# A change to a kernel

A Trainium2 kernel in raw Bass. Each change is traced through the code before it is run; then its result is given, and at the end why.

## The inputs

From the reference program:

~~~python
D_MODEL = 1024
BATCH = 1
SEQ = 4096
DEPTH = 1
DEC_BATCH = 8
DEC_SEQ = 16
PAST_LEN = 1024
CHUNK = 64
HEAD_DIM = 64
H_A = 8
KVH_A = 2
G_A = H_A // KVH_A
WINDOW = 128
WIN_CHUNKS = WINDOW // CHUNK
H_B = 8
KVH_B = 2
G_B = H_B // KVH_B
H_IDX = 4
D_IDX = 64
TOPK_MAX = 256
Q_BLOCK = 128
N_BUCKETS = 32
MAX_DIST = 128
H_TOT = H_A + H_B
D_A = H_A * HEAD_DIM
D_B = H_B * HEAD_DIM
D_MIX = D_A + D_B
EPS = 1e-6
SPLIT_SIZES = (D_A, KVH_A * HEAD_DIM, KVH_A * HEAD_DIM, D_A,
               D_B, KVH_B * HEAD_DIM, KVH_B * HEAD_DIM, D_B,
               H_IDX * D_IDX, D_IDX, H_IDX)
N_IN = sum(SPLIT_SIZES)
SPLIT_POINTS = tuple(int(c) for c in np.cumsum(SPLIT_SIZES)[:-1])
kernel_name = 'hybrid_stream_swa_sink_dsa_step'
_drawn_inputs = setup_inputs
def setup_inputs(seed: int = 0) -> dict:
    key = jax.random.key(seed)
    ks = jax.random.split(key, 16)
    f = jnp.float32
    w_win = min(WINDOW, PAST_LEN)
    return {
        'x_prompt': jax.random.normal(ks[0], (BATCH, SEQ, D_MODEL), f),
        'x_sample': jax.random.normal(ks[1], (DEC_BATCH, DEC_SEQ, D_MODEL), f),
        'cache_a_k': jax.random.normal(ks[2], (DEPTH, DEC_BATCH, w_win, KVH_A, HEAD_DIM), f),
        'cache_a_v': jax.random.normal(ks[3], (DEPTH, DEC_BATCH, w_win, KVH_A, HEAD_DIM), f),
        'cache_b_k': jax.random.normal(ks[4], (DEPTH, DEC_BATCH, PAST_LEN, KVH_B, HEAD_DIM), f),
        'cache_b_v': jax.random.normal(ks[5], (DEPTH, DEC_BATCH, PAST_LEN, KVH_B, HEAD_DIM), f),
        'cache_b_kidx': jax.random.normal(ks[6], (DEPTH, DEC_BATCH, PAST_LEN, D_IDX), f),
        'norm_g': 1.0 + 0.02 * jax.random.normal(ks[7], (DEPTH, D_MODEL), f),
        'w_in': jax.random.normal(ks[8], (DEPTH, D_MODEL, N_IN), f) * D_MODEL ** -0.5,
        'q_norm_a': 1.0 + 0.02 * jax.random.normal(ks[9], (DEPTH, HEAD_DIM), f),
        'k_norm_a': 1.0 + 0.02 * jax.random.normal(ks[10], (DEPTH, HEAD_DIM), f),
        'q_norm_b': 1.0 + 0.02 * jax.random.normal(ks[11], (DEPTH, HEAD_DIM), f),
        'k_norm_b': 1.0 + 0.02 * jax.random.normal(ks[12], (DEPTH, HEAD_DIM), f),
        'sink_a': 0.5 * jax.random.normal(ks[13], (DEPTH, H_A), f),
        'rel_bias': 0.5 * jax.random.normal(ks[14], (N_BUCKETS, H_TOT), f),
        'w_out': jax.random.normal(ks[15], (DEPTH, D_MIX, D_MODEL), f) * D_MIX ** -0.5,
    }
def setup_inputs(seed=0):
    import zlib
    import numpy as np
    out = dict(_drawn_inputs(seed))
    spreads = {}
    factors = {'norm_g': 2.834, 'q_norm_a': 8.0, 'q_norm_b': 8.0, 'k_norm_b': 3.133, 'sink_a': 64.0}
    for name, (base, spread) in spreads.items():
        noise = np.random.default_rng([zlib.crc32(name.encode()), seed]).standard_normal(out[name].shape)
        drawn = base * np.exp(spread * noise) if base else spread * noise
        out[name] = jnp.asarray(drawn.astype(out[name].dtype))
    for name, factor in factors.items():
        out[name] = (out[name] * factor).astype(out[name].dtype)
    return out
~~~

## The kernel

This version passes the check below. Parts that the changes do not touch are left out, as marked.

~~~python
from contextlib import ExitStack
import numpy as np
import concourse.bass as bass
from concourse import mybir
F32 = mybir.dt.float32
F32R = mybir.dt.float32r
BF16 = mybir.dt.bfloat16
I32 = mybir.dt.int32
ALU = mybir.AluOpType
ACT = mybir.ActivationFunctionType
AX = mybir.AxisListType
P = 128
D_MODEL = 1024
KC = D_MODEL // P
SEQ = 4096
BATCHES = 8
# ... lines 17 to 19 left out
HD = 64
HEADS = 8
KVH = 2
GROUP = HEADS // KVH
IDX_HEADS = 4
WINDOW = 128
TOPK = 256
BUCKETS = 32
EPS = 1e-6
N_IN = 2884
TILES = SEQ // P
SAMPLE = TILES
STEP = 512
NEAR = 2 * P
# ... lines 34 to 36 left out
WIDE = FAR_MAX + NEAR
T_COLS = 10 * P
# ... lines 39 to 41 left out
QI, KI, WI = 2560, 2816, 2880
# ... lines 43 to 55 left out
    eng.nop(nofuse=True)
class Steps:
    def __init__(self, eng, sem):
        self.eng, self.sem, self.n, self.shift = eng, sem, 0, 0
# ... lines 60 to 63 left out
def build(nc, x_prompt, x_sample, cache_a_k, cache_a_v, cache_b_k, cache_b_v, cache_b_kidx,
# ... lines 65 to 68 left out
    def scratch(name, shape, dt=F32):
        return nc.dram_tensor(name, shape, dt, kind="Internal").ap()
    qk_t = scratch("qk_t", (TILES + 1, P, T_COLS))
    gates = scratch("gates", (TILES + 1, P, D_MODEL))
    values = scratch("values", (TILES + 1, P, 3 * P))
    chosen = scratch("chosen", (TILES + 1, P, WIDE), BF16)
    qi_new = scratch("qi_new", (HD, IDX_HEADS * P))
# ... lines 76 to 87 stand in the diff
COLS = {"qa": (0, 512), "qb": (512, 1024), "kv": (1024, 1536), "idx": (1536, 1860), "ga": (1860, 2372), "gb": (2372, 2884)}
PK, PV, PQI, PKI = 1024, 1280, 1536, 2048
N_PROJ = 2176
# ... lines 91 to 96 stand in the diff
        if t >= 1:
            order += [("k", t - 1), ("qa", t - 1), ("qb", t - 1)]
# ... lines 99 to 104 left out
def units(u):
    width = (u + 1) * P
# ... lines 107 to 128 left out
def test_us(a):
    return (1.25 if a % 2 == 0 else 0.85) + 0.0011 * (a + 1) * P
def close_us(a):
    return (3.0 if a % 2 == 0 else 2.0) + (0.0078 if a % 2 == 0 else 0.0066) * (a + 1) * P
# ... lines 133 to 137 left out
def dve_us(t, slot):
    return 3.4 * (slot == 6) + 1.2 * (slot == 11) if t <= TILES else 0.0
def step_us(t):
# ... lines 141 to 148 stand in the diff
def us_at(t, slot):
    return STEP_START[t] + STEP_US[t] * slot / SLOTS
# ... lines 151 to 157 stand in the diff
            n += 1
        clock = max(clock, ready)
        for i in range(TESTS):
            while us_at(*divmod(n, SLOTS)) <= clock:
                clock += load(*divmod(n, SLOTS))
                n += 1
            while waiting and waiting[0][0] <= clock:
                clock += waiting.pop(0)[1]
            times[a, i] = clock
            clock += test_us(a)
        if first == 3:
            clock += close_us(a)
        ends[a] = clock
    return times, ends
# ... lines 172 to 178 stand in the diff
            FOUND_AT[_a] = min(FOUND_AT[_a], DVE_AT[_a + 1, TESTS - 1])
    MASK_AT[_a] = max(FOUND_AT[_a] + close_us(_a) if _a % 2 == 0 else DVE_END[_a], MASK_AT.get(_a - 1, 0.0) + 0.1) + 1.0
FAR_AWAY = 1e9
class Ticks:
    def __init__(self, eng, sem):
        self.eng, self.sem, self.n = eng, sem, 0
    def __call__(self, ins):
        ins.then_inc(self.sem, 1)
# ... lines 187 to 193 stand in the diff
        def sb(name, shape, dt=F32):
            return ctx.enter_context(nc.sbuf_tensor(name, shape, dt))
        def sem(name):
            return ctx.enter_context(nc.semaphore(name))
# ... lines 198 to 209 left out
        mask = sb("mask1", [P, SEQ], BF16)
# ... lines 211 to 261 left out
        s_sum = sem("score_ready")
        s_found = sem("act_found")
        s_taken = sem("act_found_taken")
        s_fin = sem("score_used")
# ... lines 266 to 271 stand in the diff
        xt = nc.dram_tensor("x_transposed", (LATER, P, D_MODEL), F32, kind="Internal").ap()
        block = ctx.enter_context(nc.Block())
        def row_of(a):
            return score[a % 3][:, 0:(a + 1) * P]
        @block.sync
        def _(sp):
            ringed = [0]
            sp.dma_start(ident[:, :], eye).then_inc(s_const, 16)
# ... lines 280 to 283 left out
            for i in range(4):
                for c in range(KC):
                    if i == 0:
                        for v in range(2):
                            to = w[:, c, PK + 2 * v * P:PK + 2 * (v + 1) * P].rearrange("p (a n) -> p a n", a=2)
# ... lines 289 to 291 left out
                    if i == 1:
                        for a, v in ((0, 0), (0, 1), (1, 0), (1, 1)):
                            to = w[:, c, a * STEP:(a + 1) * STEP].rearrange("p (g v d) -> p g v d", v=KVH, d=HD)[:, :, v]
# ... lines 295 to 297 left out
                    if i == 2:
                        to, of = w[:, c, 1536:1860], src[c, :, QI:N_IN]
                    else:
                        to = w[:, c, 1860:N_IN].rearrange("p (a n) -> p a n", a=2)
# ... lines 302 to 317 left out
            def store_chosen(t):
                c, k = divmod(t - 2, 4)
                far, near = (c + 1) * STEP, (t - 1) * P
                sp.wait_ge(s_mask, t - 1)
                sp.dma_start(chosen[t, :, 0:near], mask[:, 0:near]).then_inc(s_ch, 16)
# ... lines 323 to 329 stand in the diff
            for t in range(TILES + 2):
                if t >= 1:
                    chosen_until(us_at(t, 1))
                    sp.wait_ge(s_tc, PIECE["k", t - 1] + 1)
                    from_ring(qk_t[t - 1, :, 2 * STEP:2 * STEP + 2 * P], P, 2 * P)
# ... lines 335 to 387 left out
                if t >= LATER:
                    sp.wait_ge(s_ev, PROJ["gb", t] + 1)
                    from_ring(gates[t, :, STEP:2 * STEP])
                if e is not None:
                    sp.wait_ge(s_ev, PROJ["gb", e] + 1)
                    from_ring(gates[e, :, STEP:2 * STEP])
                if t == TILES:
# ... lines 395 to 407 stand in the diff
            def piece_bank(name, t):
# ... lines 409 to 416 left out
            def transpose_x(half, t):
                to = piece_bank(f"x{half}", t)
# ... lines 419 to 423 left out
            def transpose_q(a, t):
                to = piece_bank("qb" if a else "qa", t)
# ... lines 426 to 429 left out
            def transpose_k(t):
                to = piece_bank("k", t)
# ... lines 432 to 435 left out
            def transpose_indexer(t):
                to = piece_bank("iq", t)
# ... lines 438 to 441 left out
                to = piece_bank("ik", t)
# ... lines 443 to 495 left out
        def _(act):
# ... lines 497 to 619 left out
            def then(*args, **kw):
                act.wait_ge(s_act, tick.n)
                return tick(act.activation(*args, **kw))
            def search(a):
# ... lines 624 to 651 left out
                for h in (64, 32, 16, 8, 4, 2, 1):
# ... lines 653 to 658 left out
                    to = a_cand[:, n % 2:n % 2 + 1]
# ... lines 660 to 664 left out
                base = a_small[:, 1:2]
# ... lines 666 to 670 left out
                to = a_cand[:, n % 2:n % 2 + 1]
# ... lines 672 to 674 left out
                for i in range(1, 24):
                    test(c)
                    if i < 23:
                        to = a_cand[:, n % 2:n % 2 + 1]
# ... lines 679 to 681 left out
                assert tested[0] == TESTS - 1
                then(low, one, ACT.Relu, scale=-1.0)
                if a // 2 >= 3:
                    act.wait_ge(s_taken, a // 2 - 2)
# ... lines 686 to 692 stand in the diff
        def _(pool):
            tick = Ticks(pool, s_pool)
            pool.memset(power[:, :], -0.5)
            for i, v in enumerate((0.5, 2.0 ** -64, 2.0 ** -32, 2.0 ** -16,
# ... lines 697 to 721 left out
            def add_scores(u, slot):
                last = len(units(u)) - 1
                for j, (c, n) in enumerate(units(u)):
                    if unit_slot(u, j) != slot:
                        continue
                    to = row_of(u)[:, c:c + n]
# ... lines 728 to 755 left out
        def _(dve):
# ... lines 757 to 781 left out
            def choose(a, known):
                width = (a + 1) * P
                row, tie, to = row_of(a), ties[:, 0:width], mask[:, 0:width]
# ... lines 785 to 800 left out
            def choose_act(a):
                row = row_of(a)
# ... lines 803 to 805 left out
                dve.wait_ge(s_dve, n)
                n = tick(dve.scalar_tensor_tensor(low, found[:, 0:1], found[:, 2:3], step, ALU.mult, ALU.add))
                dve.wait_ge(s_dve, n)
                n = tick(dve.tensor_scalar(ties[:, 0:(a + 1) * P], row, low, 0.0, ALU.is_gt, ALU.add, accum_out=over))
                dve.wait_ge(s_dve, n)
                tick(dve.tensor_scalar(more, over, float(TOPK), None, ALU.is_ge))
                n = tick(dve.tensor_scalar(step, over, float(TOPK), found[:, 1:2], ALU.is_ge, ALU.mult))
                dve.wait_ge(s_dve, n)
                n = tick(dve.tensor_tensor(value, low, step, ALU.subtract))
                tick(dve.tensor_scalar(left, over, -1.0, float(TOPK), ALU.mult, ALU.add))
                dve.wait_ge(s_dve, tick.n)
                dve.nop(nofuse=True).then_inc(s_taken, 1)
                choose(a, value)
            def background():
# ... lines 820 to 826 stand in the diff
                        if slot == 6 and t <= TILES:
                            yield us_at(t, slot)
                            sum_heads(t)
                        if slot == 11 and t < TILES:
                            yield us_at(t, slot)
# ... lines 832 to 838 stand in the diff
            ahead = [next(work)]
            def advance(until):
                while ahead[0] <= until:
                    ahead[0] = next(work, FAR_AWAY)
            def search(a):
                width = (a + 1) * P
                row = row_of(a)
                advance(DVE_AT[a, 0])
                n = tick(dve.memset(cand[:, 0:1], 0))
                dve.wait_ge(s_sum, a - 1)
                for i in range(TESTS):
                    b = 31 - i
                    c, to = cand[:, i % 2:i % 2 + 1], cand[:, (i + 1) % 2:(i + 1) % 2 + 1]
                    dve.wait_ge(s_dve, tick.n)
                    n = tick(dve.tensor_scalar(ties[:, 0:width], row, c.bitcast(F32), 0.0, ALU.is_ge, ALU.add, accum_out=counts[:, i:i + 1]))
                    advance(DVE_AT[a, min(i + 1, TESTS - 1)])
                    dve.wait_ge(s_dve, n)
# ... lines 856 to 858 left out
                    dve.wait_ge(s_dve, n)
                    n = tick(dve.tensor_scalar(to, flag[:, :], flip, c, ALU.bitwise_xor, ALU.bitwise_xor))
                tick(dve.scalar_tensor_tensor(counts[:, :], counts[:, :], float(TOPK), counts[:, :], ALU.is_lt, ALU.mult))
                dve.wait_ge(s_dve, tick.n)
                n = tick(dve.tensor_reduce(over, counts[:, :], AX.X, ALU.max))
                dve.wait_ge(s_dve, n)
                n = tick(dve.tensor_scalar(left, over, -1.0, float(TOPK), ALU.mult, ALU.add))
# ... lines 866 to 872 stand in the diff
def top_keys(nc, dve, step, score, picks, ties, bits, stat, weights, s_cand, s_cnt, act_share):
    found, cand, bit, flag = (bits[:, i:i + 1] for i in range(4))
    sign, rank, need, counted = (stat[:, i:i + 1] for i in range(4))
    over, least, value, left = (stat[:, i:i + 1] for i in (5, 6, 7, 10))
    act_cand, act_sum, limit = stat[:, 8:9], stat[:, 9:10], stat[:, 11:12]
    for i in range(31):
        step(dve.memset(weights[:, i:i + 1], float(1 << (30 - i))))
    def choose(width, start, picks_free):
        cols = act_share(width)
        mine = width - cols
        row, junk = score[:, 0:width], ties[:, 0:width]
        step(dve.tensor_scalar(junk, row, 0.0, 0.0, ALU.is_ge, ALU.add, accum_out=counted))
# ... lines 885 to 904 left out
        low = found.bitcast(F32)
        step(dve.tensor_scalar(junk, row, low, 0.0, ALU.is_gt, ALU.add, accum_out=over))
# ... lines 907 to 925 left out
N_JOBS = 6 * TILES
# ... lines 927 to 932 left out
def n_steps(n):
    t, k = divmod(n, 6)
    return 2 if k < 2 else -(-(t + 1) // 4)
# ... lines 936 to 948 left out
    width = (t + 1) * P
# ... lines 950 to 952 left out
    far, parts = (t + 1) * P - near_of(t), []
# ... lines 954 to 994 left out
def units_through(n):
    return max(at for (kind, m, j), at in UNIT.items() if kind == "score" and m <= n) + 1
def mixed_by(t, b):
    return UNIT["gate", t, b] + 1
STEP_AT = {_s: _i for _i, _s in enumerate((_n, _g) for _n in range(N_JOBS) for _g in range(n_steps(_n)))}
def exp_pieces(n):
# ... lines 1001 to 1004 left out
    width = (t + 1) * P
# ... lines 1006 to 1023 left out
EXP_AT = {}
for _s in ["first"] + list(STEP_AT):
# ... lines 1026 to 1036 stand in the diff
        def sem(name):
# ... lines 1038 to 1044 stand in the diff
        qb = [sb(f"qb_{i}", [P, GROUP, P]) for i in range(2)]
        ka = sb("ka", [P, 2, P])
        va = [sb(f"va_{i}", [P, 2, P]) for i in range(2)]
        mask = [sb(f"mask_{i}", [P, SEQ], BF16) for i in range(2)]
# ... lines 1049 to 1054 stand in the diff
        sink = sb("sink", [P, HEADS])
        bias_in = sb("bias_in", [BUCKETS, 2 * HEADS])
        hot_in = sb("hot_in", [BUCKETS, 383])
        ramp_sb = sb("ramp_sb", [2 * HEADS, 383])
        far_bias = sb("far_bias", [P, HEADS])
        part_a = sb("part_a", [P, GROUP])
        part = sb("part", [P, 2, 2, 10])
# ... lines 1062 to 1085 left out
        s_m = [sem(f"mask_loaded_{i}") for i in range(2)]
# ... lines 1087 to 1089 left out
        s_used = sem("scores_used")
# ... lines 1091 to 1099 left out
        s_gc = sem("gate_copied")
# ... lines 1101 to 1106 stand in the diff
            sp.dma_start(ident[:, :], eye).then_inc(s_c, 16)
            sp.dma_start(bias_in[:, :], rel_bias).then_inc(s_c, 16)
            sp.dma_start(hot_in[:, :], one_hot).then_inc(s_c, 16)
            sp.dma_start(sink[:, :], bass.AP(sink_a.tensor, 0, [[0, P], [1, HEADS]])).then_inc(s_c, 16)
            sp.dma_start(far_bias[:, :], bass.AP(rel_bias.tensor, 15 * 2 * HEADS + HEADS, [[0, P], [1, HEADS]])).then_inc(s_c, 16)
            def load_keys(i):
                many = PART // P
                sp.dma_start(kT[:, i * PART:(i + 1) * PART].rearrange("p (o n) -> p o n", n=P),
                             qk_t[i * many:(i + 1) * many, :, 9 * P:10 * P].rearrange("o p n -> p o n")).then_inc(s_kraw[i], 16)
            def load_part(i):
                many = PART // P
                sp.dma_start(v[:, i * many:(i + 1) * many, :],
                             values[i * many:(i + 1) * many, :, P:2 * P].rearrange("o p n -> p o n")).then_inc(s_v[i], 16)
            def load_qa(t):
# ... lines 1121 to 1125 left out
                else:
                    sp.dma_start(ka[:, 1, :], qk_t[0, :, 8 * P:9 * P]).then_inc(s_ka, 16)
            def load_q(t):
                if t >= 2:
                    sp.wait_ge(s_unit, units_through(6 * t - 7))
                sp.dma_start(qb[t % 2][:, :, :], qk_t[t, :, 4 * P:8 * P].rearrange("p (g n) -> p g n", g=GROUP)).then_inc(s_qb[t % 2], 16)
            def load_values(t):
                if t >= 2:
                    sp.wait_ge(s_pv, STEP_AT[6 * t - 11, 1] + 1)
                if t:
                    sp.dma_start(va[t % 2][:, :, :], values[t - 1:t + 1, :, 0:P].rearrange("o p n -> p o n")).then_inc(s_va, 16)
                else:
                    sp.dma_start(va[0][:, 1, :], values[0, :, 0:P]).then_inc(s_va, 16)
            def load_mask(t):
                c = (t - 2) // 4
# ... lines 1141 to 1146 stand in the diff
            load_q(0)
            load_keys(0)
            load_values(0)
            sp.wait_ge(s_rampc, 1)
            sp.dma_start(ramp[:, :, 0:RAMP - 1].rearrange("i h n -> h i n"),
                         ramp_sb[:, :].unsqueeze(1).to_broadcast([2 * HEADS, P, RAMP - 1])).then_inc(s_ramps, 16)
            sp.wait_ge(s_ramps, 16)
            for a in range(2):
                sp.dma_start(table[:, a, :, :], bass.AP(ramp.tensor, a * HEADS * RAMP + 127,
                                                        [[2 * HEADS * RAMP - 1, P], [RAMP, HEADS], [1, NEAR]])).then_inc(s_tab, 16)
# ... lines 1157 to 1160 left out
            sp.dma_start(gate[:, :], gates[0]).then_inc(s_gate, 16)
            for i in range(1, PARTS):
                load_keys(i)
# ... lines 1164 to 1172 stand in the diff
                if t >= 1 and t + 1 < TILES:
                    load_qa(t + 1)
                    load_values(t + 1)
                    load_mask(t + 1)
                    load_q(t + 1)
                sp.wait_ge(s_used, mixed_by(t, 0))
                sp.dma_start(mixed[t, :, 0:STEP], mixT[0][:, :]).then_inc(s_store[0], 16)
                if t + 1 < TILES:
                    sp.wait_ge(s_gp, 2 * t + 2)
                    sp.dma_start(gate[:, :], gates[t + 1]).then_inc(s_gate, 16)
            sp.wait_ge(s_store[0], 16 * TILES)
            sp.wait_ge(s_store[1], 16 * TILES)
# ... lines 1185 to 1190 stand in the diff
                    pool.wait_ge(s_m[t % 2], 32 * (t // 2))
# ... lines 1192 to 1200 stand in the diff
            pe.wait_ge(s_c, 16 * 5)
            pe.matmul(bank[0:2 * HEADS, 0:383], bias_in[:, :], hot_in[:, :], start=True, stop=True).then_inc(s_ramp, 1)
            pe.wait_ge(s_rampc, 1)
            def score(n, j):
# ... lines 1205 to 1207 left out
                if at >= 2:
                    pe.wait_ge(s_used, at - 1)
                s = slots[at % 2]
                if k < 2:
# ... lines 1212 to 1214 left out
                    for i in range(2):
                        for vh in range(KVH):
                            half = slice(vh * HD, (vh + 1) * HD)
# ... lines 1218 to 1223 left out
                for c0 in range(0, w, 2 * P):
                    m = min(2 * P, w - c0)
                    for h in range(2):
                        vh, g = divmod(b_head(k, h), GROUP)
                        half = slice(vh * HD, (vh + 1) * HD)
# ... lines 1229 to 1282 left out
            for n in range(N_JOBS):
                for g in range(n_steps(n)):
# ... lines 1285 to 1287 left out
                    last = (n, g)
# ... lines 1289 to 1296 left out
        def _(act):
            def exponential(kind, n, i):
# ... lines 1299 to 1304 left out
                if k < 2:
# ... lines 1306 to 1309 left out
                    out, bias = a_sums[:, h:h + 1], top_a[:, k, i:i + 1]
                else:
# ... lines 1312 to 1315 left out
                    out, bias = b_sums[:, t % 2, b_head(k, h), i // 2:i // 2 + 1], top[:, k % 2, h:h + 1]
                act.activation(at, at, ACT.Exp, bias=bias, accum_out=out).then_inc(s_exp, 1)
            def copy_gate(t, b):
                at = UNIT["gate", t, b]
                act.wait_ge(s_unit, at + 1)
# ... lines 1321 to 1326 stand in the diff
                for g in range(n_steps(n)):
                    at = STEP_AT[n, g]
# ... lines 1329 to 1332 left out
                    act.activation(pT[0][at % 2][:, 0:cols], t_bank[0][:, 0:cols], ACT.Copy).then_inc(s_c0, 1)
                    for x in PLAN[n, g]:
                        exponential(*x)
# ... lines 1336 to 1341 stand in the diff
            tick = Ticks(dve, s_dve)
            tick(dve.memset(mask[0][:, 0:P], 0.0))
            tick(dve.memset(mask[1][:, 0:NEAR], 0.0))
            dve.wait_ge(s_dve, tick.n)
            tick(dve.memset(mask[0][0:CHUNK, P - CHUNK:P], NEG))
            tick(dve.memset(mask[1][0:CHUNK, NEAR - CHUNK:NEAR], NEG))
            dve.wait_ge(s_dve, tick.n)
            dve.nop(nofuse=True).then_inc(s_zero, 1)
            dve.wait_ge(s_ramp, 1)
            dve.tensor_copy(ramp_sb[:, :], bank[0:2 * HEADS, 0:383]).then_inc(s_rampc, 1)
# ... lines 1352 to 1358 left out
            def use(n, j):
# ... lines 1360 to 1363 left out
                if k < 2:
# ... lines 1365 to 1372 left out
                    dve.wait_ge(s_dve, m)
                    m = tick(dve.tensor_tensor(part_a[:, :].rearrange("p (v g) -> p v g", v=KVH), part_a[:, :].rearrange("p (v g) -> p v g", v=KVH),
                                               sink[:, :].rearrange("p (v g) -> p v g", v=KVH)[:, :, 2 * k:2 * k + 2], ALU.max))
                    dve.wait_ge(s_dve, m)
                    if t:
                        dve.wait_ge(s_exp, exps_of_job(n - 6))
                        dve.wait_ge(s_sink, HEADS * t)
                    dve.tensor_scalar(top_a[:, k, :], part_a[:, :], -1.0, None, ALU.mult).then_inc(s_top, 1)
                    return
                parts = [(i, p) for i, p in enumerate(biased_parts(n)) if c_in(p[0], *score_units(n)[j])]
                for h in range(2):
                    head, c = b_head(k, h), score_units(n)[j][0]
# ... lines 1385 to 1391 stand in the diff
                        dve.nop(nofuse=True)
                        ins = dve.tensor_tensor_reduce(row[k % 2][:, h, c0:c0 + w0], s[:, h * STEP + c0 - c:h * STEP + c0 - c + w0], more,
                                                       1.0, PAD, ALU.add, ALU.max, part[:, k % 2, h, i:i + 1])
                ins.then_inc(s_used, 1)
            def c_in(c0, c, w):
                return c <= c0 < c + w
            def finish_top(n):
                k, many = n % 6, len(biased_parts(n))
                dve.wait_ge(s_used, max(UNIT["score", n, j] for j in range(len(score_units(n)))) + 1)
                if n >= 6:
                    dve.wait_ge(s_exp, exps_of_job(job_whose_row(n)))
                dve.tensor_reduce(top[:, k % 2, 0:2], part[:, k % 2, :, 0:many], AX.X, ALU.max, negate=True).then_inc(s_top, 1)
            def scale_gate(t, b):
# ... lines 1405 to 1412 left out
                dve.wait_ge(s_dve, m)
                m = tick(dve.reciprocal(rinv[:, :], total[:, :]))
                dve.wait_ge(s_dve, m)
# ... lines 1416 to 1419 left out
                dve.tensor_tensor(scaled[:, :].rearrange("p (h d) -> p h d", d=HD),
                                  gate[:, b * STEP:(b + 1) * STEP].rearrange("p (h d) -> p h d", d=HD),
                                  rinv[:, :].unsqueeze(2).to_broadcast([P, HEADS, HD]), ALU.mult).then_inc(s_gp, 1)
            def mix(t, b):
                done = (6 * t + 1, 1) if b == 0 else (6 * t + 5, n_steps(6 * t + 5) - 1)
# ... lines 1425 to 1430 stand in the diff
                t, k = divmod(n, 6)
# ... lines 1432 to 1435 left out
                for g in range(n_steps(n)):
# ... lines 1437 to 1442 left out
                    for kind, m, j in PLACED[n, g]:
                        if kind == "score":
# ... lines 1445 to 1450 stand in the diff
            mix(TILES - 1, 1)
NEW = BATCHES * DEC
S_WIDE = PAST + DEC
S_NEAR = WINDOW + DEC
# ... lines 1455 to 1479 left out
        def sb(name, shape, dt=F32):
            return ctx.enter_context(nc.sbuf_tensor(name, shape, dt))
        def sem(name):
            return ctx.enter_context(nc.semaphore(name))
# ... lines 1484 to 1510 left out
        mask = sb("mask3", [P, BATCHES, S_WIDE], BF16)
        table = sb("table3", [P, 2, S_NEAR])
        near_bias = sb("near_bias3", [P, BATCHES, S_NEAR])
# ... lines 1514 to 1535 left out
        slot = bank[:, 4 * STEP:7 * STEP]
# ... lines 1537 to 1539 left out
        s_m = [sem(f"mix_loaded_{i}") for i in range(2)]
        s_x = [sem(f"x_in_loaded_{i}") for i in range(2)]
        s_y = sem("y_projected")
        s_sum = sem("y_summed")
# ... lines 1544 to 1575 left out
        s_dve = sem("dve_ticks3")
# ... lines 1577 to 1968 left out
    args = [nc.dram_tensor(n, a.shape, mybir.dt.from_np(a.dtype), kind="ExternalInput").ap() for n, a in arrays.items()]
# ... lines 1970 to 1973 left out
~~~

## The check

Each version is built for the chip and then run in the instruction-level simulator with its race detector on. The run must end, and the outputs must be finite and agree with the reference within bounds. A version can fail by a data race, a semaphore race, a deadlock, NaN or inf, wrong values, a read of memory that it has not written, or a refusal by the build. The simulator fills memory that was never written with NaN and refuses most reads of bytes that still belong to an earlier tile. The race detector takes semaphore waits and drains, with what follows from them, as order. Queue order serves between TensorE's matmuls and transposes, except in the row-tile case below; on another engine it does not order a compute instruction's write after an earlier compute instruction's read, whatever the distance. It also counts as data races, when nothing orders them, two engines on one PSUM bank and 32-partition quadrant, reads included; two matmuls from different row tiles of one tiling mode into one bank and quadrant; and two Pool instructions in which different Q7 cores both read or both write the same 16 partitions, the cores being counted from each operand's start partition. A wait on an engine's compute instruction covers its earlier compute instructions. Most reads of SBUF or PSUM bytes last written under another tensor's name are refused, padding included.

## Change 1, to the kernel above

~~~diff
--- before.py
+++ after.py
@@ -76,12 +76,13 @@
     ki_new = scratch("ki_new", (HD, P))
     wi_new = scratch("wi_new", (P, IDX_HEADS))
     ramp = scratch("ramp", (P, 2 * HEADS, RAMP))
+    late = scratch("late", (len(LATE_TILES), P, SEQ))
     stage_one(nc, x_prompt, x_sample, norm_g, w_in, q_norm_a, k_norm_a, q_norm_b, k_norm_b,
-              eye, qk_t, gates, values, chosen, qi_new, ki_new, wi_new,
+              eye, qk_t, gates, values, chosen, late, qi_new, ki_new, wi_new,
               a_k_prompt, a_v_prompt, b_k_prompt, b_v_prompt, b_kidx_prompt,
               a_k_sample, a_v_sample, b_k_sample, b_v_sample, b_kidx_sample)
     mixed = scratch("mixed", (TILES, P, D_MODEL))
-    stage_two(nc, rel_bias, sink_a, one_hot, eye, qk_t, gates, values, chosen, ramp, mixed, a_k_prompt, a_v_prompt)
+    stage_two(nc, rel_bias, sink_a, one_hot, eye, qk_t, gates, values, chosen, late, ramp, mixed, a_k_prompt, a_v_prompt)
     stage_last(nc, x_prompt, x_sample, w_out, mixed, cache_a_k, cache_a_v, cache_b_k, cache_b_v, cache_b_kidx, rel_bias, sink_a, eye,
                qk_t, gates, values, qi_new, ki_new, wi_new, chosen, ramp, y_prompt, y_sample, a_k_sample, a_v_sample)
 GROUPS = ("kv", "qa", "qb", "idx", "ga", "gb")
@@ -91,6 +92,8 @@
 SLOTS = 12
 BIG = float(2 ** 100)
 TESTS = 32
+SEARCHED = TILES - 1
+LATE_TILES = tuple(range(SEARCHED, TILES))
 def pieces_in_order():
     order = [("x0", 0), ("x1", 0)]
     for t in range(TILES + 2):
@@ -141,8 +144,9 @@
     if t > TILES + 1:
         return 100.0
     a = min(max(t - 2, 2), TILES - 1)
+    both = min(a // 2 * 2 + 1, SEARCHED - 1)
     act = 16 * test_us(a // 2 * 2) + sum(act_us(t, s) for s in range(SLOTS))
-    dve = 16 * test_us(a // 2 * 2 + 1) + (close_us(a // 2 * 2) + close_us(a // 2 * 2 + 1)) / 2 + sum(dve_us(t, s) for s in range(SLOTS))
+    dve = 16 * test_us(both) * (both % 2) + (close_us(a // 2 * 2) + close_us(both)) / 2 + sum(dve_us(t, s) for s in range(SLOTS))
     return max(8.5 * len(groups_of_step(t) if t <= TILES else ()) + 8.0 + 4.0 * len(units(max(t - 1, 0))), act, dve)
 STEP_US = [step_us(_t) for _t in range(TILES + 12)]
 STEP_START = [sum(STEP_US[:_t]) for _t in range(TILES + 12)]
@@ -151,7 +155,7 @@
 def search_times(first, load, extra):
     times, ends, clock, n = {}, {}, 0.0, 0
     waiting = sorted(extra)
-    for a in range(first, TILES, 2):
+    for a in range(first, SEARCHED, 2):
         ready = us_at(a + 1, 8.7)
         while us_at(*divmod(n, SLOTS)) <= ready:
             clock = max(clock, us_at(*divmod(n, SLOTS))) + load(*divmod(n, SLOTS))
@@ -172,7 +176,7 @@
 ACT_AT, ACT_END = search_times(2, act_us, [])
 DVE_AT, DVE_END = search_times(3, dve_us, [(ACT_END[a] + 1.0, close_us(a)) for a in ACT_END])
 FOUND_AT, MASK_AT = {}, {}
-for _a in range(2, TILES):
+for _a in range(2, SEARCHED):
     if _a % 2 == 0:
         FOUND_AT[_a] = max(ACT_END[_a] + 1.0, DVE_END.get(_a - 1, 0.0) + 0.1)
         if _a + 1 in DVE_END:
@@ -187,7 +191,7 @@
         self.n += 1
         return self.n
 def stage_one(nc, x_prompt, x_sample, norm_g, w_in, q_norm_a, k_norm_a, q_norm_b, k_norm_b,
-              eye, qk_t, gates, values, chosen, qi_new, ki_new, wi_new,
+              eye, qk_t, gates, values, chosen, late, qi_new, ki_new, wi_new,
               a_k_prompt, a_v_prompt, b_k_prompt, b_v_prompt, b_kidx_prompt,
               a_k_sample, a_v_sample, b_k_sample, b_v_sample, b_kidx_sample):
     with ExitStack() as ctx:
@@ -266,6 +270,7 @@
         s_mask = sem("mask_ready")
         s_ch = sem("mask_stored")
         s_last = sem("sample_stored")
+        s_late = sem("late_scores_stored")
         s_act = sem("act_ticks")
         s_dve = sem("dve_ticks")
         s_pool = sem("pool_ticks")
@@ -323,7 +328,7 @@
                 sp.dma_start(chosen[t, :, far:far + NEAR], mask[:, near:near + NEAR]).then_inc(s_ch, 16)
             stored = [2]
             def chosen_until(us):
-                while stored[0] < TILES and MASK_AT[stored[0]] <= us:
+                while stored[0] < SEARCHED and MASK_AT[stored[0]] <= us:
                     store_chosen(stored[0])
                     stored[0] += 1
             sp.wait_ge(s_made, 1)
@@ -395,13 +400,17 @@
                     sp.dma_start(a_k_sample[0, :, WINDOW - DEC:].rearrange("b t h d -> b t (h d)"), proj[:, PK:PK + P]).then_inc(s_last, 16)
                     sp.dma_start(a_v_sample[0, :, WINDOW - DEC:].rearrange("b t h d -> b t (h d)"), proj[:, PV:PV + P]).then_inc(s_last, 16)
                     sp.dma_start(wi_new, weight[:, t % 2, :]).then_inc(s_last, 16)
+            for a in LATE_TILES:
+                sp.wait_ge(s_sum, a - 1)
+                sp.dma_start(late[a - SEARCHED, :, 0:(a + 1) * P], row_of(a)).then_inc(s_late, 16)
             chosen_until(FAR_AWAY)
             for i in range(2):
                 sp.wait_ge(s_ring[i], 16 * ((ringed[0] + 1 - i) // 2))
             sp.wait_ge(s_kv, 64 * (TILES + 1))
             sp.wait_ge(s_ki, 16 * (TILES + 1))
             sp.wait_ge(s_last, 48)
-            sp.wait_ge(s_ch, 16 * 2 * (TILES - 2))
+            sp.wait_ge(s_ch, 16 * 2 * (SEARCHED - 2))
+            sp.wait_ge(s_late, 16 * len(LATE_TILES))
         @block.tensor
         def _(pe):
             pe.wait_ge(s_const, 16 * 8)
@@ -686,7 +695,7 @@
                 then(found[:, 0:1], low, ACT.Identity, bias=c, scale=a_step[:, 23:24])
                 tick(act.activation(found[:, 1:2], a_step[:, 23:24], ACT.Copy))
                 act.activation(found[:, 2:3], sign, ACT.Copy).then_inc(s_found, 1)
-            for a in range(2, TILES, 2):
+            for a in range(2, SEARCHED, 2):
                 search(a)
             advance(us_at(TILES + 4, 0))
         @block.gpsimd
@@ -820,7 +829,7 @@
                 taken = 2
                 for t in range(TILES + 5):
                     for slot in (0, 3, 6, 9, 11):
-                        while taken < TILES and FOUND_AT[taken] <= us_at(t, slot):
+                        while taken < SEARCHED and FOUND_AT[taken] <= us_at(t, slot):
                             yield FOUND_AT[taken]
                             choose_act(taken)
                             taken += 2
@@ -832,7 +841,7 @@
                             split_q(t)
                             split_k(t)
                 yield FAR_AWAY - 1
-                while taken < TILES:
+                while taken < SEARCHED:
                     choose_act(taken)
                     taken += 2
             work = background()
@@ -866,7 +875,7 @@
                 dve.wait_ge(s_dve, n)
                 advance(max(DVE_END[a] - 1.0, FOUND_AT[a - 1]))
                 choose(a, cand[:, TESTS % 2:TESTS % 2 + 1].bitcast(F32))
-            for a in range(3, TILES, 2):
+            for a in range(3, SEARCHED, 2):
                 search(a)
             advance(FAR_AWAY - 1)
 CHOICE_STEPS = 31 * 3 + 20
@@ -1026,11 +1035,26 @@
     for _x in PLAN[_s]:
         if _x[0] == "exp":
             EXP_AT[_x] = len(EXP_AT)
+QUARTER = 1024
+LATE_SPANS = {1: ((3, 27, 28),), 2: ((3, 18, 19), (20, 28, 29))}[len(LATE_TILES)]
+def wide_steps(first, last):
+    return [(n, g) for n in range(6 * first, 6 * last + 6) if n % 6 >= 2 for g in range(n_steps(n))]
+def quarters(a):
+    return [(c, min(QUARTER, (a + 1) * P - c)) for c in range(0, (a + 1) * P, QUARTER)]
+LATE_ACT = {_s: 0 for _s in STEP_AT}
+LATE_DVE = {_s: 0 for _s in STEP_AT}
+for _a, (_first, _last, _close) in zip(LATE_TILES, LATE_SPANS):
+    _steps, _many = wide_steps(_first, _last), TESTS * (len(quarters(_a)) + 1) + 2
+    for _i in range(_many):
+        LATE_ACT[_steps[_i * len(_steps) // _many]] += 1
+    _steps, _many = wide_steps(_close, _close), 2 + 5 * len(quarters(_a)) + 1
+    for _i in range(_many):
+        LATE_DVE[_steps[_i * len(_steps) // _many]] += 1
 def exps_of_job(n):
     return max(EXP_AT[x] for x in exp_pieces(n) if x[0] == "exp") + 1
 def exps_for(n, g, h):
     return EXP_AT["exp", n, a_place(g, h) if n % 6 < 2 else 2 * (g // 2) + h] + 1
-def stage_two(nc, rel_bias, sink_a, one_hot, eye, qk_t, gates, values, chosen, ramp, mixed, a_k_prompt, a_v_prompt):
+def stage_two(nc, rel_bias, sink_a, one_hot, eye, qk_t, gates, values, chosen, late, ramp, mixed, a_k_prompt, a_v_prompt):
     with ExitStack() as ctx:
         def sb(name, shape, dt=F32):
             return ctx.enter_context(nc.sbuf_tensor(name, shape, dt))
@@ -1038,7 +1062,7 @@
             return ctx.enter_context(nc.semaphore(name))
         ident = sb("ident2", [P, P])
         table = sb("table", [P, 2, HEADS, NEAR])
-        near_bias = [sb(f"near_bias_{i}", [P, HEADS, NEAR]) for i in range(2)]
+        near_bias = sb("near_bias", [P, HEADS, NEAR])
         kT = sb("kT", [P, SEQ])
         v = sb("v", [P, TILES, P])
         qa = sb("qa", [P, GROUP, P])
@@ -1049,6 +1073,21 @@
         row_a = [sb(f"row_a_{i}", [P, GROUP * A_WIDE]) for i in range(2)]
         row = [sb(f"row_{i}", [P, 2, ROW]) for i in range(2)]
         pT = [[sb(f"pT_{h}_{i}", [P, STEP]) for i in range(2)] for h in range(2)]
+        late_row = sb("late_row", [P, SEQ])
+        late_mask = sb("late_mask", [P, SEQ], BF16)
+        late_tie = sb("late_tie", [P, SEQ], mybir.dt.int8)
+        late_junk = sb("late_junk", [P, QUARTER], mybir.dt.int8)
+        l_const = sb("l_const", [P, 12 + len(LATE_TILES)])
+        l_steps = sb("l_steps", [P, 24])
+        l_step = sb("l_step", [P, 24])
+        l_sums = sb("l_sums", [P, 8])
+        l_sum = sb("l_sum", [P, 1])
+        l_sign = sb("l_sign", [P, 4])
+        l_cand = sb("l_cand", [P, 2])
+        l_small = sb("l_small", [P, 2])
+        l_found = sb("l_found", [P, 3])
+        l_over = sb("l_over", [P, 4])
+        l_pick = sb("l_pick", [P, 6])
         gate = sb("gate2", [P, D_MODEL])
         scaled = sb("scaled", [P, STEP])
         mixT = [sb(f"mixT_{i}", [P, STEP]) for i in range(2)]
@@ -1101,6 +1140,11 @@
         s_store = [sem(f"mix_stored_{i}") for i in range(2)]
         s_win = sem("window_stored")
         s_dve = sem("dve_ticks2")
+        s_lmade = sem("late_constants_made")
+        s_lrow = sem("late_row_loaded")
+        s_lfound = sem("late_found")
+        s_lmask = sem("late_mask_ready")
+        s_lact = sem("late_act_ticks")
         block = ctx.enter_context(nc.Block())
         @block.sync
         def _(sp):
@@ -1141,6 +1185,11 @@
                 far, near = (c + 1) * STEP, (t - 1) * P
                 sp.wait_ge(s_used, units_through(6 * t - 7))
                 sp.wait_ge(s_near, t - 1)
+                if t in LATE_TILES:
+                    sp.wait_ge(s_lmask, LATE_TILES.index(t) + 1)
+                    sp.dma_start(mask[t % 2][:, 0:near], late_mask[:, 0:near]).then_inc(s_m[t % 2], 16)
+                    sp.dma_start(mask[t % 2][:, near:near + NEAR], late_mask[:, near:near + NEAR]).then_inc(s_m[t % 2], 16)
+                    return
                 sp.dma_start(mask[t % 2][:, 0:near], chosen[t, :, 0:near]).then_inc(s_m[t % 2], 16)
                 sp.dma_start(mask[t % 2][:, near:near + NEAR], chosen[t, :, far:far + NEAR]).then_inc(s_m[t % 2], 16)
             load_qa(0)
@@ -1164,9 +1213,17 @@
                 load_part(i)
             sp.dma_start(a_k_prompt[0, 0].rearrange("t h d -> t (h d)"), values[TILES - 1, :, 2 * P:3 * P]).then_inc(s_win, 16)
             sp.dma_start(a_v_prompt[0, 0].rearrange("t h d -> t (h d)"), values[TILES - 1, :, 0:P]).then_inc(s_win, 16)
+            def load_late(i):
+                if i:
+                    sp.wait_ge(s_lmask, i)
+                width = (LATE_TILES[i] + 1) * P
+                sp.dma_start(late_row[:, 0:width], late[i, :, 0:width]).then_inc(s_lrow, 16)
+            load_late(0)
             for t in range(TILES + 1):
                 if t >= 1:
                     sp.wait_ge(s_used, mixed_by(t - 1, 1))
+                if t in [close + 1 for _, _, close in LATE_SPANS[:-1]]:
+                    load_late([close + 1 for _, _, close in LATE_SPANS].index(t) + 1)
                     sp.dma_start(mixed[t - 1, :, STEP:2 * STEP], mixT[1][:, :]).then_inc(s_store[1], 16)
                 if t == TILES:
                     continue
@@ -1185,6 +1242,15 @@
             sp.wait_ge(s_win, 32)
         @block.gpsimd
         def _(pool):
+            for i, value in enumerate((0.5, 2.0 ** -64, 2.0 ** -32, 2.0 ** -16,
+                                       (2.0 ** 8 + 2.0 ** -8) / 2, (2.0 ** 4 + 2.0 ** -4) / 2, (2.0 ** 2 + 2.0 ** -2) / 2, 1.25,
+                                       0.75, -0.75 * 2.0 ** -96, 2.0, 2.0 ** -126)):
+                pool.memset(l_const[:, i:i + 1], value)
+            for i, a in enumerate(LATE_TILES):
+                pool.memset(l_const[:, 12 + i:13 + i], (a + 1) * P - 2 * TOPK + 1.5)
+            for i in range(1, 24):
+                pool.memset(l_steps[:, i - 1:i], 2.0 ** -i)
+            pool.memset(l_steps[:, 23:24], -2.0 ** -23).then_inc(s_lmade, 1)
             for t in range(TILES):
                 n, width = near_of(t), (t + 1) * P
                 if t >= 2:
@@ -1192,9 +1258,9 @@
                 else:
                     pool.wait_ge(s_zero, 1)
                     pool.wait_ge(s_tabm, 1)
-                if t >= 2:
-                    pool.wait_ge(s_used, units_through(6 * t - 7))
-                pool.tensor_tensor(near_bias[t % 2][:, :, NEAR - n:], table[:, 1, :, NEAR - n:],
+                if t:
+                    pool.wait_ge(s_used, units_through(6 * t - 1))
+                pool.tensor_tensor(near_bias[:, :, NEAR - n:], table[:, 1, :, NEAR - n:],
                                    mask[t % 2][:, width - n:width].unsqueeze(1).to_broadcast([P, HEADS, n]), ALU.add).then_inc(s_near, 1)
         @block.tensor
         def _(pe):
@@ -1321,6 +1387,76 @@
                 if t:
                     act.wait_ge(s_store[b], 16 * t)
                 act.activation(mixT[b][:, :], slots[at % 2][:, 0:STEP], ACT.Copy).then_inc(s_gc, 1)
+            late_tick = Ticks(act, s_lact)
+            def then(*args, **kw):
+                act.wait_ge(s_lact, late_tick.n)
+                return late_tick(act.activation(*args, **kw))
+            def late_search():
+                half, part, floor, first, zero = (l_const[:, i:i + 1] for i in (0, 8, 9, 10, 11))
+                two_low = {64: l_const[:, 1:2], 32: l_const[:, 2:3], 16: l_const[:, 3:4]}
+                mean = {8: l_const[:, 4:5], 4: l_const[:, 5:6], 2: l_const[:, 6:7], 1: l_const[:, 7:8]}
+                sign, back, limit, one = (l_sign[:, i:i + 1] for i in range(4))
+                low, base = l_small[:, 0:1], l_small[:, 1:2]
+                act.wait_ge(s_lmade, 1)
+                for i, a in enumerate(LATE_TILES):
+                    width, parts = (a + 1) * P, quarters(a)
+                    edge = float(width - 2 * TOPK + 1)
+                    act.wait_ge(s_lrow, 16 * (i + 1))
+                    def count(c, scale):
+                        for q, (c0, n) in enumerate(parts):
+                            act.wait_ge(s_lact, late_tick.n)
+                            late_tick(act.activation(late_junk[:, 0:n], late_row[:, c0:c0 + n], ACT.Sign, bias=c, scale=scale,
+                                                     accum_out=l_sums[:, q:q + 1]))
+                            yield
+                        then(l_sums[:, 4:4 + len(parts)], l_sums[:, 0:len(parts)], ACT.Copy, accum_out=l_sum[:, :])
+                    def compare():
+                        then(one, l_sum[:, :], ACT.Sign, bias=limit, scale=-1.0)
+                    yield from count(zero, -1.0)
+                    then(sign, l_sum[:, :], ACT.Sign, bias=l_const[:, 12 + i:13 + i], scale=-1.0)
+                    then(back, sign, ACT.Copy, scale=-1.0)
+                    then(limit, sign, ACT.Identity, bias=half, scale=edge)
+                    yield
+                    c, n = first, 0
+                    for h in (64, 32, 16, 8, 4, 2, 1):
+                        yield from count(c, back)
+                        compare()
+                        if h >= 16:
+                            then(low, one, ACT.Relu)
+                            then(low, low, ACT.Identity, bias=two_low[h], scale=2.0 ** h - 2.0 ** -h)
+                        else:
+                            then(low, one, ACT.Identity, bias=mean[h], scale=(2.0 ** h - 2.0 ** -h) / 2)
+                        to = l_cand[:, n % 2:n % 2 + 1]
+                        then(to, c, ACT.Copy, scale=low)
+                        c, n = to, n + 1
+                        yield
+                    yield from count(c, back)
+                    compare()
+                    then(low, one, ACT.Identity, bias=part, scale=0.25)
+                    then(base, c, ACT.Copy, scale=low)
+                    yield
+                    then(low, base, ACT.Sign, bias=floor, scale=2.0 ** 30)
+                    then(low, low, ACT.Relu)
+                    then(base, base, ACT.Copy, scale=low)
+                    then(l_step[:, :], l_steps[:, :], ACT.Copy, scale=base)
+                    to = l_cand[:, n % 2:n % 2 + 1]
+                    then(to, base, ACT.Copy, scale=1.5)
+                    c, n = to, n + 1
+                    yield
+                    for m in range(1, 24):
+                        yield from count(c, back)
+                        compare()
+                        if m < 23:
+                            to = l_cand[:, n % 2:n % 2 + 1]
+                            then(to, one, ACT.Identity, bias=c, scale=l_step[:, m:m + 1])
+                            c, n = to, n + 1
+                            yield
+                    then(low, one, ACT.Relu, scale=-1.0)
+                    then(l_found[:, 0:1], low, ACT.Identity, bias=c, scale=l_step[:, 23:24])
+                    then(l_found[:, 1:2], l_step[:, 23:24], ACT.Copy)
+                    act.wait_ge(s_lact, late_tick.n)
+                    act.activation(l_found[:, 2:3], sign, ACT.Copy).then_inc(s_lfound, 1)
+                    yield
+            late_work = late_search()
             for x in PLAN["first"]:
                 exponential(*x)
             for n in range(N_JOBS):
@@ -1336,6 +1472,10 @@
                     for kind, m, j in PLACED[n, g]:
                         if kind == "gate":
                             copy_gate(m, j)
+                    for _ in range(LATE_ACT[n, g]):
+                        next(late_work, None)
+            for _ in late_work:
+                pass
             copy_gate(TILES - 1, 1)
         @block.vector
         def _(dve):
@@ -1385,7 +1525,7 @@
                     for i, (c0, w0, near) in parts:
                         if near:
                             dve.wait_ge(s_near, t + 1)
-                            more = near_bias[t % 2][:, head, NEAR - (t + 1) * P + c0:NEAR - (t + 1) * P + c0 + w0]
+                            more = near_bias[:, head, NEAR - (t + 1) * P + c0:NEAR - (t + 1) * P + c0 + w0]
                         else:
                             dve.wait_ge(s_m[t % 2], 32 * (t // 2))
                             more = mask[t % 2][:, c0:c0 + w0]
@@ -1425,6 +1565,57 @@
                 dve.wait_ge(s_gc, 2 * t + b + 1)
                 dve.wait_ge(s_pv, STEP_AT[done] + 1)
                 dve.tensor_tensor(mixT[b][:, :], oT[b], mixT[b][:, :], ALU.mult).then_inc(s_used, 1)
+            def late_close():
+                over, left, value, low, step, more = (l_pick[:, i:i + 1] for i in range(6))
+                for i, a in enumerate(LATE_TILES):
+                    width, parts = (a + 1) * P, quarters(a)
+                    dve.wait_ge(s_lfound, i + 1)
+                    m = tick(dve.tensor_scalar(step, l_found[:, 2:3], 0.0, l_found[:, 1:2], ALU.is_lt, ALU.mult))
+                    dve.wait_ge(s_dve, m)
+                    tick(dve.scalar_tensor_tensor(low, l_found[:, 0:1], l_found[:, 2:3], step, ALU.mult, ALU.add))
+                    yield
+                    for q, (c, n) in enumerate(parts):
+                        dve.wait_ge(s_dve, tick.n)
+                        tick(dve.tensor_scalar(late_tie[:, c:c + n], late_row[:, c:c + n], low, 0.0, ALU.is_gt, ALU.add, accum_out=l_over[:, q:q + 1]))
+                        yield
+                    dve.wait_ge(s_dve, tick.n)
+                    m = tick(dve.tensor_reduce(over, l_over[:, 0:len(parts)], AX.X, ALU.add))
+                    dve.wait_ge(s_dve, m)
+                    tick(dve.tensor_scalar(more, over, float(TOPK), None, ALU.is_ge))
+                    m = tick(dve.tensor_scalar(step, over, float(TOPK), l_found[:, 1:2], ALU.is_ge, ALU.mult))
+                    dve.wait_ge(s_dve, m)
+                    tick(dve.tensor_tensor(value, low, step, ALU.subtract))
+                    tick(dve.tensor_scalar(left, over, -1.0, float(TOPK), ALU.mult, ALU.add))
+                    yield
+                    for q, (c, n) in enumerate(parts):
+                        if i:
+                            dve.wait_ge(s_m[LATE_TILES[i - 1] % 2], 32 * (LATE_TILES[i - 1] // 2))
+                        dve.wait_ge(s_dve, tick.n)
+                        tick(dve.tensor_scalar(late_mask[:, c:c + n], late_row[:, c:c + n], value, -BIG, ALU.is_le, ALU.mult))
+                        yield
+                    for q, (c, n) in enumerate(parts):
+                        dve.wait_ge(s_dve, tick.n)
+                        tick(dve.tensor_scalar(late_tie[:, c:c + n], late_row[:, c:c + n], value, None, ALU.is_equal))
+                        yield
+                    dve.wait_ge(s_dve, tick.n)
+                    row, tie = late_row[:, 0:width], late_tie[:, 0:width]
+                    m = tick(dve.tensor_tensor_scan(row, tie, tie, 0.0, ALU.add, ALU.max))
+                    dve.wait_ge(s_dve, m)
+                    tick(dve.scalar_tensor_tensor(left, late_row[:, width - 1:width], more, left, ALU.mult, ALU.add))
+                    yield
+                    for q, (c, n) in enumerate(parts):
+                        dve.wait_ge(s_dve, tick.n)
+                        tick(dve.scalar_tensor_tensor(late_tie[:, c:c + n], late_row[:, c:c + n], left, late_tie[:, c:c + n], ALU.is_le, ALU.mult))
+                        yield
+                    for q, (c, n) in enumerate(parts):
+                        dve.wait_ge(s_dve, tick.n)
+                        tick(dve.scalar_tensor_tensor(late_mask[:, c:c + n], late_tie[:, c:c + n], BIG, late_mask[:, c:c + n], ALU.mult, ALU.add))
+                        if q < len(parts) - 1:
+                            yield
+                    dve.wait_ge(s_dve, tick.n)
+                    dve.nop(nofuse=True).then_inc(s_lmask, 1)
+                    yield
+            late_work = late_close()
             use(0, 0)
             use(1, 0)
             for n in range(N_JOBS):
@@ -1445,6 +1636,8 @@
                             use(m, j)
                         else:
                             mix(m, j)
+                    for _ in range(LATE_DVE[n, g]):
+                        next(late_work, None)
                 for m in range(n, min(n + 5, N_JOBS)):
                     if m % 6 >= 2 and job_whose_row(m) == n:
                         finish_top(m)
~~~

### Trace

1. The hunks in order.
- `build`: DRAM scratch `late` of shape (1, 128, 4096), passed to stages one and two.
- Module constants: `SEARCHED = 31`, `LATE_TILES = (31,)`.
- `step_us`, `search_times` and the `FOUND_AT` loop: schedule bounds fall from 32 to 31.
- Stage one: new semaphore `s_late`; the row of tile 31 is stored to `late`; the `s_ch` total shrinks; ACT and DVE searches stop before tile 31.
- Module tables: `LATE_SPANS`, `LATE_ACT`, `LATE_DVE`.
- Stage two buffers: `near_bias` becomes one buffer; `late_*` and `l_*` are added, with five semaphores.
- Stage two SP: `load_mask` gets a late branch; `load_late` is added; two lines enter the tile loop.
- Stage two Pool: memsets into `l_const` and `l_steps`; a new wait before `near_bias`.
- Stage two ACT: `late_search`, advanced by `LATE_ACT`.
- Stage two DVE: `near_bias` index, `late_close`, advanced by `LATE_DVE`.

2. Schedule bounds in stage one. ACT takes `range(2, 31, 2)`, last 30; DVE takes `range(3, 31, 2)`, last 29. Does a table miss a key? `FOUND_AT[30]` uses `ACT_END[30]` and `DVE_END.get(29)`, and `_a + 1 in DVE_END` is false for 31. `MASK_AT` covers 2..30, and `chosen_until` stops at 31. Chosen tiles are 29, each with two stores, so `16 * 2 * (31 - 2)` = 928 is met. In `step_us` at a = 31, `both` = min(31, 30) = 30 and `both % 2` is 0, so no DVE test is charged. All counts agree.

3. The late store. `sp.wait_ge(s_sum, a - 1)` with a = 31 waits for 30, the form the DVE search used (`dve.wait_ge(s_sum, a - 1)`). It reads `score[31 % 3]` = `score[1]`, columns 0..4095. No tile 34 exists to refill that buffer. Could SP block here while tile 28's masks still need storing? Row 31 needs the buffer that tile 28 held. The pacing lines are partly left out; nothing printed closes a cycle. `s_late` reaches 16 and is awaited before the end of the block.

4. Late tables. For tile 31, `quarters(31)` is four pieces of 1024. ACT work is 32 * 5 + 2 = 162 pieces over tiles 3..27. DVE work is 2 + 20 + 1 = 23 pieces over tile 28. The generator yields 1 + 4 + 1 + 4 + 4 + 1 + 4 + 3 + 1 = 23. The last piece increments `s_lmask`. The count fits.

5. Pool constants. `l_const` has 13 columns; indices 0..11 and 12 are written. `l_steps[:, i - 1:i]` for i = 1..23 fills columns 0..22, and column 23 carries `then_inc(s_lmade, 1)`. `act.wait_ge(s_lmade, 1)` precedes ACT's reads, and a wait on an engine's compute instruction covers its earlier compute instructions. Every constant has a writer before its reader.

6. Single `near_bias`. Pool for t waits `s_used >= units_through(6 * t - 1)`, so every score unit of tile t - 1 has been consumed before the overwrite. DVE reads after `s_near >= t + 1`. For t = 1 the wait covers units of jobs 0..5, which need only `s_near` = 1. The reuse is ordered, with less overlap.

7. ACT search. `late_row` is loaded by `load_late(0)` and awaited by `s_lrow >= 16`. `count` waits on `s_lact` before each piece, so writes of `late_junk` are ordered. `l_sums[:, 4:8]` stays within 8 columns. `l_cand` alternates 0 and 1. DVE overwrites `late_row` in the scan only after `s_lfound`, which is the final ACT instruction. ACT computes inside fp32 per the Trainium skill on ScalarE, and the operands are SBUF. No fault here.

8. The SP tile loop. After the change it reads: `if t >= 1:` / `sp.wait_ge(s_used, mixed_by(t - 1, 1))`, then `if t in [close + 1 for _, _, close in LATE_SPANS[:-1]]:` / `load_late(...)`, and then, at the same indentation, the unchanged line `sp.dma_start(mixed[t - 1, :, STEP:2 * STEP], mixT[1][:, :]).then_inc(s_store[1], 16)`. In the version before, that store stood under `if t >= 1:`. Under which condition does it run now? It belongs to the new `if`.

9. The new condition with real numbers. `len(LATE_TILES)` is 1, so `LATE_SPANS` is `((3, 27, 28),)` and `LATE_SPANS[:-1]` is empty. The list is `[]`; `t in []` is false for t = 0, 1, 16 and 32. The store of the second half of `mixed` is issued on no trip, where it ran 32 times before. No other printed line increments `s_store[1]`; the `mixT[0]` store increments `s_store[0]` only.

10. Who waits for it. `copy_gate(t, b)` has `if t: act.wait_ge(s_store[b], 16 * t)`. At t = 0, b = 1 there is no wait. At t = 1, b = 1 ACT waits for `s_store[1] >= 16` while the value stays 0. ACT runs in order, so it stops there. `mix(1, 1)` on DVE waits `s_gc >= 2 * 1 + 1 + 1` = 4, which needs that copy. SP at t = 2 waits `s_used >= mixed_by(1, 1)`, which `mix(1, 1)` would supply. Even without these, SP's closing `sp.wait_ge(s_store[1], 16 * TILES)` asks for 512 against 0. The stall holds on every schedule.

11. Remaining places. Space: 29 KiB of large late buffers plus under 1 KiB of small ones, less the 8 KiB `near_bias` copy. The sizes of `row` and `row_a` rest on constants left out, so the total cannot be formed. `load_mask(31)` waits `s_lmask >= 1` from tile 28's close, far past the stall at tile 1. The two loads into `mask[31 % 2]` keep two increments of 16 on `s_m[1]`, matching `32 * (31 // 2+ ...)`-style counts. Correction: the printed wait is `32 * (t // 2)` = 480, and tiles 3..31 odd are 15 loads of 32 = 480, which agrees.

12. Weighing. The lost store of `mixT[1]` is certain and met in tile 1 of stage two, before any late search begins. No printed line gives an earlier race, and the build has no visible reason to refuse. The forecast is that ACT waits for ever on `s_store[1]`, with DVE and SP waiting behind it.

Verdict before the run: it deadlocks (chance of passing: 2 in 100).

### Result

The version deadlocked.

~~~text
DeadlockException: Deadlock detected!
simulate(): machine quiescent with 6 timeline(s) still parked — deadlock:
  Core 0: ACT is stuck at I-39400 (Activation, kernel.py:1389): mix_stored_1 (Sem176) is 0 and must be >= 16. Nothing found on this core adds to it.
  Core 0: PL is stuck at I-19929 (EventSemaphore, just before kernel.py:1263): mask_loaded_1 (Sem160) is 0 and must be >= 32. SP I-19415 (DMACopy, kernel.py:1193) would add 16, but comes 5 instructions after I-19408, where SP is stuck; 29 more instructions would add to it.
  Core 0: DVE is stuck at I-45442 (EventSemaphore, just before kernel.py:1567): gate_copied (Sem174) is 3 and must be >= 4. ACT I-39400 (Activation, kernel.py:1389) would add 1, but ACT is stuck at it; 60 more instructions would add to it.
  Core 0: PE is stuck at I-20373 (EventSemaphore, just before kernel.py:1309): p_copied_0 (Sem170) is 17 and must be >= 18. ACT I-39403 (Activation, kernel.py:1469) would add 1, but comes 2 instructions after I-39400, where ACT is stuck; 686 more instructions would add to it.
  Core 0: SP is stuck at I-19408 (EventSemaphore, just before kernel.py:1167): scores_used (Sem164) is 19 and must be >= 20. DVE I-45443 (TensorTensor, kernel.py:1567) would add 1, but comes 1 instruction after I-45442, where DVE is stuck; 684 more instructions would add to it.
~~~

## Trying a fix

Steps 8 to 10 found this: ACT's park on mix_stored_1 (0, must be >= 16) is the missing `mixT[1]` store; DVE's gate_copied 3 of 4 and SP's scores_used 19 of 20 follow. The store must return under `if t >= 1:`, ahead of the conditional `load_late`.

~~~diff
--- before.py
+++ after.py
@@ -1223,7 +1223,7 @@
                 if t >= 1:
                     sp.wait_ge(s_used, mixed_by(t - 1, 1))
+                    sp.dma_start(mixed[t - 1, :, STEP:2 * STEP], mixT[1][:, :]).then_inc(s_store[1], 16)
                 if t in [close + 1 for _, _, close in LATE_SPANS[:-1]]:
                     load_late([close + 1 for _, _, close in LATE_SPANS].index(t) + 1)
-                    sp.dma_start(mixed[t - 1, :, STEP:2 * STEP], mixT[1][:, :]).then_inc(s_store[1], 16)
                 if t == TILES:
                     continue
~~~

The store runs for t = 1 to 32 after `mixed_by(t - 1, 1)`, so `s_store[1]` gains 16 a tile and ends at the awaited 512. No buffer or semaphore is added. The run had already passed stage one and the build. What the deadlock may have hidden is the late search, its close in tile 28, and the mask copy for tile 31; their printed waits and counts agree, so a pass is likely. Chance of passing: 88 in 100.

The patched version passed the check.

The run confirms that the store was the only obstacle to the check; the patched version was not run on a chip. The patch cures the fault: the moved line issues the 32 stores again, in their place before the change. It gives up no overlap and no part of the change, and with one late tile `load_late` in the loop still never runs. No other printed place needs mending.

## Why change 1 failed

The rule comes from the code: a wait for a count needs an increment that is issued, and a Python statement is issued only under the condition that its indentation gives it. Before the change `if t >= 1:` alone governed the store, which matched every wait on `s_store[1]`. A chip would be harmed too (not run): the semaphore never rises, which the Trainium skill's page on debugging hangs calls an unsatisfiable wait.

The trace in hindsight. Steps 8 to 10 decided it, and they hold: the store's new parent condition, the empty list, and ACT's wait at tile 1 of stage two. Step 3's pacing and step 11's space total rested on left-out lines. The first run had already settled both: the version was built, so the buffers fit, and every engine had reached stage two in the simulator. The patched version's pass adds, for the simulator, the single `near_bias` and the late search. No second fault showed.

To carry over. When a new `if` is inserted above an existing statement in a loop, check which condition that statement now falls under, and evaluate the condition for the actual constants. Then list every wait on the semaphore that statement increments.
